# A change to a kernel

A Trainium2 kernel in raw Bass. Each change is traced through the code before it is run; then its result is given, and at the end why.

## The inputs

From the reference program:

~~~python
D_MODEL = 1024
BATCH = 1
SEQ = 256
DEPTH = 2
GRID_W = 64
HEAD_DIM = 64
NORM_EPS = 1e-6
RW_HEADS = 8
RW_DIM = RW_HEADS * HEAD_DIM
DECAY_RANK = 64
ICLR_RANK = 64
GATE_RANK = 128
RWKV_GN_EPS = 64e-5
RW_IN = 3 * RW_DIM + DECAY_RANK + ICLR_RANK + GATE_RANK
ATT_HEADS = 8
ATT_KV_HEADS = 2
ATT_DIM = ATT_HEADS * HEAD_DIM
ATT_KV_DIM = ATT_KV_HEADS * HEAD_DIM
ATT_IN = ATT_DIM + 2 * ATT_KV_DIM
Q_BLOCK = 128
ROPE_THETA = 10000.0
E_IN = RW_IN + ATT_IN
GLA_HEADS = 4
GLA_DK = D_MODEL // 2
GLA_DV = D_MODEL
GLA_DKH = GLA_DK // GLA_HEADS
GLA_DVH = GLA_DV // GLA_HEADS
GLA_GATE_RANK = 16
GLA_GATE_NORM = 16.0
GLA_CHUNK = 64
O_IN = 2 * GLA_DK + GLA_DV + GLA_GATE_RANK + GLA_DV
D_FF = 2816
N_EXPERTS = 8
TOP_K = 2
D_FF_EXPERT = 3584
MOE_BLOCK = 128
N_EVEN = (DEPTH + 1) // 2
N_ODD = DEPTH // 2
kernel_name = 'hybrid_rwkv7_gqa_gla_moe_encoder'
~~~

The reference program's inputs, by name, type and shape:

~~~text
x: float32 [1, 256, 1024]
e_norm1: float32 [1, 1024]
e_w_in: float32 [1, 1024, 2560]
e_shift_mu: float32 [1, 1792]
e_w0_f: float32 [1, 512]
e_w_up_f: float32 [1, 64, 512]
e_w0_b: float32 [1, 512]
e_w_up_b: float32 [1, 64, 512]
e_a0_f: float32 [1, 512]
e_a_up_f: float32 [1, 64, 512]
e_a0_b: float32 [1, 512]
e_a_up_b: float32 [1, 64, 512]
e_g_up: float32 [1, 128, 512]
e_k_k: float32 [1, 512]
e_k_a: float32 [1, 512]
e_r_k: float32 [1, 512]
e_gn_w: float32 [1, 512]
e_gn_b: float32 [1, 512]
e_q_norm: float32 [1, 64]
e_k_norm: float32 [1, 64]
e_w_out: float32 [1, 1024, 1024]
e_norm2: float32 [1, 1024]
e_ffn_gate: float32 [1, 1024, 2816]
e_ffn_up: float32 [1, 1024, 2816]
e_ffn_down: float32 [1, 2816, 1024]
o_norm1: float32 [1, 1024]
o_w_in: float32 [1, 1024, 3088]
o_gate_up_f: float32 [1, 16, 512]
o_gate_bias_f: float32 [1, 512]
o_gate_up_b: float32 [1, 16, 512]
o_gate_bias_b: float32 [1, 512]
o_out_norm: float32 [1, 256]
o_w_out: float32 [1, 1024, 1024]
o_norm2: float32 [1, 1024]
o_router: float32 [1, 1024, 8]
o_exp_gate: float32 [1, 8, 1024, 3584]
o_exp_up: float32 [1, 8, 1024, 3584]
o_exp_down: float32 [1, 8, 3584, 1024]
~~~

## The kernel

This version passes the check below. Parts that the changes do not touch are left out, as marked.

~~~python
import concourse.bass as bass
from concourse import mybir
from contextlib import ExitStack
import numpy as np
D, S = 1024, 256
P = 128
KT = D // P
TT = S // P
HD = 64
RW = 512
RT = RW // P
C = 64
# ... lines 13 to 17 left out
E = 8
FE = 3584
FET = FE // P
CAP = 96
# ... lines 22 to 25 left out
GROUP = 3
# ... lines 27 to 64 left out
W_LO = W_HI + 2 * GROUP * D
N_SCRATCH = W_LO + 2 * GROUP * D
TOP = 229344
# ... lines 68 to 71 left out
def program(nc, io):
# ... lines 73 to 76 left out
    mul, add, sub = ALU.mult, ALU.add, ALU.subtract
# ... lines 78 to 80 left out
    def sem(name):
        return ctx.enter_context(nc.semaphore(name))
    with ctx:
        ring = sb("ring", [P, RING, GROUP * D])
        xT = sb("xT", [P, KT, S])
# ... lines 86 to 91 left out
        ps = [ctx.enter_context(nc.psum_tensor(f"bank{i}", [P, 512], f32)) for i in range(8)]
# ... lines 93 to 101 left out
        def area(at, *shape):
            n = int(np.prod(shape))
            v = scratch[:, at:at + n]
            if len(shape) == 1:
                return v
            names = "abcde"[:len(shape)]
            return v.rearrange(f"p ({' '.join(names)}) -> p {' '.join(names)}", **dict(zip(names, shape)))
        def two(b, n=2):
            return ps[b][:, :].rearrange("p (a b) -> p a b", a=n)
        def parts(name, at, shape):
            return tuple(nc.alloc_sbuf_tensor_at(f"{name}_{part}", [P] + shape, f32r, offset=TOP - 4 * (N_SCRATCH - a))
                         for part, a in zip(("high", "low"), at))
        x_split = parts("x", (X_HI, X_LO), [KT, S])
        w_split = parts("w", (W_HI, W_LO), [2, GROUP * D])
        def high_part(dst, src):
            return nc.scalar.activation(dst, src, ACT.Copy)
        def low_part(dst, src, high):
            return nc.vector.tensor_tensor(dst, src, high.bitcast(f32), sub)
# ... lines 120 to 123 left out
        ident = cst("ident")
        consts_loaded, rest_loaded, x_loaded = sem("consts_loaded"), sem("rest_loaded"), sem("x_loaded")
        slot_loaded = [sem(f"slot_loaded{i}") for i in range(RING)]
        back_loaded = [sem(f"back_loaded{i}") for i in range(RING)]
        front_high, back_high, front_split, back_split = (sem(n) for n in ("front_high", "back_high", "front_split", "back_split"))
        tile_done = sem("tile_done")
        x_high_ready, x_split_ready = sem("x_high_ready"), sem("x_split_ready")
        dve_order, act_order = sem("dve_order"), sem("act_order")
        squares_ready, sum_ready, rstd_ready, xn_ready = (sem(n) for n in ("squares_ready", "sum_ready", "rstd_ready", "xn_ready"))
# ... lines 133 to 141 left out
        def load_group(sp, g, src):
# ... lines 143 to 146 left out
            else:
                sp.dma_start(ring[:, g % RING, 0:2 * D], src[:, 0:2 * D]).then_inc(slot_loaded[g % RING], 16)
                sp.dma_start(ring[:, g % RING, 2 * D:], src[:, 2 * D:]).then_inc(back_loaded[g % RING], 16)
# ... lines 150 to 161 left out
        def split_high(act, g, free=None):
# ... lines 163 to 165 left out
            for n in range(GROUP):
                high_part(piece(w_split[0], g % 2, n), piece(ring, g % RING, n)).then_inc(back_high if n == 2 else front_high, 1)
# ... lines 168 to 178 left out
        def x_high(act, src, pairs=range(4), ready=None):
            for j in pairs:
                if ready:
                    ready(j)
                high_part(x_split[0][:, 2 * j:2 * j + 2], src[:, 2 * j:2 * j + 2]).then_inc(x_high_ready, 1)
        def x_low(dve, m, src, pairs=range(4), before=0):
            for i, j in enumerate(pairs):
                dve.wait_ge(x_high_ready, 4 * m + before + i + 1)
                two_tiles = slice(2 * j, 2 * j + 2)
                low_part(x_split[1][:, two_tiles], src[:, two_tiles], x_split[0][:, two_tiles]).then_inc(x_split_ready, 1)
# ... lines 189 to 204 left out
        def norm_scale(dve, n, gain):
            dve.wait_ge(rstd_ready, n + 1)
            for k in range(KT):
                nc.vector.scalar_tensor_tensor(xn[:, k], xT[:, k], par(gain, k), rstd[:, :], mul, mul).then_inc(xn_ready, 1)
        def norm_scale_split(dve, n, gain, m):
            dve.wait_ge(rstd_ready, n + 1)
            for j in range(4):
                for k in (2 * j, 2 * j + 1):
                    nc.vector.scalar_tensor_tensor(xn[:, k], xT[:, k], par(gain, k), rstd[:, :], mul, mul).then_inc(xn_ready, 1)
# ... lines 214 to 228 left out
        x_transposed, xT_ready, proj_copied = (sem(n) for n in ("x_transposed", "xT_ready", "proj_copied"))
        with nc.Block(no_gpsimd_drain=True) as block:
            @block.sync
            def _(sp):
                for t in range(TT):
                    sp.dma_start(x_tok[:, t], io["x"][t * P:(t + 1) * P, :]).then_inc(x_loaded, 16)
                first = CONST["cos"][0]
                sp.dma_start(const[:, 0:first], io["const"][:, 0:first]).then_inc(consts_loaded, 16)
                sp.dma_start(param[:, :], io["param"]).then_inc(consts_loaded, 16)
                for g in range(RING):
                    load_group(sp, g, stream[g])
                    if g == 1:
                        sp.dma_start(const[:, first:], io["const"][:, first:]).then_inc(rest_loaded, 16)
                        sp.dma_start(small[:, :], io["small"]).then_inc(rest_loaded, 16)
                load_ahead(sp, G_IN0, G_IN0 + N_IN0 - 1)
            @block.tensor
            def _(pe):
# ... lines 246 to 275 left out
            def _(act):
                act.wait_ge(consts_loaded, 32)
                split_high(act, 0)
                norm_rstd(act, 0)
                x_high(act, xn, ready=xn_pair(act, 0))
                split_high(act, 1)
                for j in range(10):
                    g = (2 * j + 1) // GROUP + 2
                    if g < N_IN0 and g > (2 * j - 1) // GROUP + 2:
                        split_high(act, g, GROUP * (g - 1))
                    act.wait_ge(tile_done, 2 * j + 2)
                    if j < 7:
                        dst = proj[:, 2 * j:2 * j + 2, 1:S + 1]
                    elif j < 9:
                        dst = qk[:, 2 * (j - 7):2 * (j - 7) + 2]
                    else:
                        nc.scalar.activation(qk[:, 4], ps[j % 4][:, 0:S], ACT.Copy)
                        nc.scalar.activation(v_tok.rearrange("p t n -> p (t n)"), ps[j % 4][:, S:2 * S], ACT.Copy)
                        break
                    nc.scalar.activation(dst, two(j % 4), ACT.Copy).then_inc(proj_copied, 1)
            @block.vector
            def _(dve):
                dve.wait_ge(consts_loaded, 32)
                for j in range(4):
                    dve.wait_ge(x_transposed, j + 1)
                    nc.vector.tensor_copy(xT[:, 2 * j:2 * j + 2], two(j)).then_inc(xT_ready, 1)
                dve.wait_ge(xT_ready, 4)
                norm_squares(dve, 0, squares0)
                split_low(dve, 0)
                norm_scale_split(dve, 0, "e_norm1", 0)
                split_low(dve, 1)
                dve_then(dve, nc.vector.memset(proj[:, :, 0:1], 0.0))
                dve_then(dve, nc.vector.memset(proj[:, :, S + 1:S + 2], 0.0))
                for j in range(7):
                    g = (2 * j + 1) // GROUP + 2
                    if g < N_IN0 and g > (2 * j - 1) // GROUP + 2:
                        split_low(dve, g)
                    dve.wait_ge(proj_copied, j + 1)
                    pair = proj[:, 2 * j:2 * j + 2]
                    dve_then(dve, nc.vector.tensor_tensor(shift_sum, pair[:, :, 0:S], pair[:, :, 2:S + 2], add))
                    dve_then(dve, nc.vector.scalar_tensor_tensor(shift_sum, shift_sum, 0.5, pair[:, :, 1:S + 1], mul, sub))
                    for i in range(2):
                        dve_then(dve, nc.vector.scalar_tensor_tensor(shifted[2 * j + i], shift_sum[:, i], par("mu", 2 * j + i),
                                                                     pair[:, i, 1:S + 1], mul, add))
# ... lines 320 to 323 left out
        (qk_sq_ready, qk_sum_ready, qk_rstd_ready, qk_normed, rotated, rope_ready, scores_ready, max_ready, exp_ready,
         probs_ready, probs_turned, turned_copied, heads_ready, heads_copied) = (
            sem(n) for n in ("qk_sq_ready", "qk_sum_ready", "qk_rstd_ready", "qk_normed", "rotated", "rope_ready", "scores_ready",
# ... lines 327 to 330 left out
        A, R, B, K = (area(at, 2, RT, S) for at in (A_, R_, B_, K_))
# ... lines 332 to 347 left out
        (low_ready, ranks_ready, sig_ready, kk_sq_ready, kk_sum_ready, kk_floor_ready, kk_scale_ready, gate_done, gate_copied,
         run_ready, scales_ready, bonus_in, bonus_sum) = (
            sem(n) for n in ("low_ready", "ranks_ready", "sig_ready", "kk_sq_ready", "kk_sum_ready", "kk_floor_ready",
                             "kk_scale_ready", "gate_done", "gate_copied", "run_ready", "scales_ready", "bonus_in", "bonus_sum"))
        kk_sq, kk_scale = run[:, 0], run[:, 1]
        with nc.Block(no_gpsimd_drain=True) as block:
            @block.vector
            def _(dve):
# ... lines 356 to 372 left out
                nc.vector.tensor_tensor(rope_flat, rope_flat, sq_qk, add).then_inc(rope_ready, 1)
# ... lines 374 to 443 left out
            def _(act):
# ... lines 445 to 462 left out
                for n in range(2):
                    nc.scalar.activation(halves(gate, n), two(6 + n), ACT.Copy).then_inc(gate_copied, 1)
# ... lines 465 to 472 left out
                def copy_turned(u):
# ... lines 474 to 476 left out
                    nc.scalar.activation(probs_t[:, u % 2], two(4 + u % 2), ACT.Copy).then_inc(turned_copied, 1)
                def copy_heads(i):
                    act.wait_ge(heads_ready, 2 * i + 2)
                    nc.scalar.activation(yT[:, 4 + i], ps[6 + i % 2][:, 0:S], ACT.Copy).then_inc(heads_copied, 1)
# ... lines 481 to 501 left out
            def _(pe):
# ... lines 503 to 584 left out
        (grams_ready, grams_taken_dve, grams_taken_act, w_ready, w_copied, u_ready, u_copied, y_ready, y_taken, s_ready,
         state_ready) = (sem(n) for n in names)
        inverse_ready = [sem(f"inverse_ready{q}") for q in range(2)]
        product_ready = [sem(f"product_ready{q}") for q in range(2)]
        product_masked = [sem(f"product_masked{q}") for q in range(2)]
        blocks_ready = [sem(f"blocks_ready{q}") for q in range(2)]
# ... lines 591 to 607 left out
        with nc.Block(no_gpsimd_drain=True) as block:
            @block.tensor
            def _(pe):
# ... lines 611 to 709 left out
            def _(act):
                for s in range(0, NCH, 2):
                    for q in range(2):
                        o = slots[q]
                        for n, (name, bank) in enumerate((("MT", 1), ("Bt", 5), ("Kt", 6), ("Vt", 7))):
                            if name == "Vt" and s + q >= 2:
                                continue
                            act.wait_ge(grams_ready, gram_groups(s + q) + bank + 1)
                            if name == "MT":
                                act.wait_ge(grams_ready, gram_groups(s + q) + 3)
                                for d in range(2):
                                    last = nc.scalar.activation(o[name][:, RT * d:RT * (d + 1)], side_by_side(1 + d)[:, :, 0], ACT.Copy)
                            else:
                                last = nc.scalar.activation(o[name], bank8(bank), ACT.Copy)
                            last.then_inc(grams_taken_act, 1)
                    for r in (s, s + 1):
                        act.wait_ge(w_ready, r + 1)
                        nc.scalar.activation(W, bank8(4), ACT.Copy).then_inc(w_copied, 1)
                        act.wait_ge(u_ready, r + 1)
                        nc.scalar.activation(U, bank8(5), ACT.Copy).then_inc(u_copied, 1)
            @block.vector
            def _(dve):
# ... lines 732 to 742 left out
                for s in range(0, NCH, 2):
                    for q in range(2):
# ... lines 745 to 755 left out
                        nc.vector.tensor_tensor(o["XT"], o["XT"], eye, add).then_inc(inverse_ready[q], 1)
# ... lines 757 to 767 left out
                            nc.vector.tensor_tensor(dirs(slots[q]["P"]), dirs(bank8(4 * q)), both(f"level{LEVELS[n]}"), mul)\
# ... lines 769 to 787 left out
        (mean_ready, centred, var_ready, y_rstd_ready, gated) = (
            sem(n) for n in ("mean_ready", "centred", "var_ready", "y_rstd_ready", "gated"))
        with nc.Block(no_gpsimd_drain=True) as block:
            @block.tensor
            def _(pe):
                for n in range(2):
                    nc.tensor.matmul(ps[n][:, :], cst("headsum"), halves(yA, n), start=True, stop=True).then_inc(mean_ready, 1)
                for n in range(2):
                    pe.wait_ge(centred, n + 1)
                    nc.tensor.matmul(ps[2 + n][:, :], cst("headsum"), halves(y_sq, n), start=True, stop=True).then_inc(var_ready, 1)
            @block.scalar
            def _(act):
                split_high(act, G_OUT0)
                x_high(act, yT, (2, 3))
                for n in range(2):
                    act.wait_ge(var_ready, n + 1)
                    act_then(act, nc.scalar.activation(halves(y_rstd, n), two(2 + n), ACT.Ln, scale=1.0 / HD, bias=par("gn_eps")))
                for n in range(2):
                    nc.scalar.activation(halves(y_rstd, n), halves(y_rstd, n), ACT.Exp, scale=-0.5).then_inc(y_rstd_ready, 1)
                x_high(act, yT, (0, 1), lambda j: act.wait_ge(gated, j + 1))
            @block.vector
            def _(dve):
                for n in range(2):
                    dve.wait_ge(mean_ready, n + 1)
                    dve_then(dve, nc.vector.scalar_tensor_tensor(halves(yA, n), two(n), -1.0 / HD, halves(yA, n), mul, add))
                    nc.vector.tensor_tensor(halves(y_sq, n), halves(yA, n), halves(yA, n), mul).then_inc(centred, 1)
                split_low(dve, G_OUT0)
                x_low(dve, 1, yT, (2, 3))
                for n in range(2):
                    dve.wait_ge(y_rstd_ready, n + 1)
                    y = halves(yA, n)
                    dve_then(dve, nc.vector.tensor_tensor(y, y, halves(y_rstd, n), mul))
                    for i in (2 * n, 2 * n + 1):
                        dve_then(dve, nc.vector.tensor_scalar(yA[:, i], yA[:, i], par("gn_w", i), par("gn_b", i), mul, add))
                    dve_then(dve, nc.vector.tensor_tensor(y, y, halves(bonus, n), add))
                    nc.vector.tensor_tensor(y, y, halves(gate, n), mul).then_inc(gated, 1)
                for n in range(2):
                    x_low(dve, 1, yT, (n,), 2 + n)
        out_added = sem("out_added")
# ... lines 827 to 837 left out
        def add_out(dve, use, first_tile, squares):
            for n in range(4):
                dve.wait_ge(tile_done, first_tile + 2 * n + 2)
                x = xT[:, 2 * n:2 * n + 2]
                nc.vector.tensor_tensor(x, x, two(n), add).then_inc(out_added, 1)
                dve.wait_ge(out_added, 8 * use + n + 1)
# ... lines 844 to 848 left out
        (acc_zero, pair_done, silu_ready, product_done, hidden_high, hidden_ready, down_done) = (
            sem(n) for n in ("acc_zero", "pair_done", "silu_ready", "product_done", "hidden_high", "hidden_ready", "down_done"))
        with nc.Block(no_gpsimd_drain=True) as block:
            @block.sync
            def _(sp):
                load_ahead(sp, G_IN0 + N_IN0 - 1, G_FFN + FT)
            @block.tensor
            def _(pe):
# ... lines 857 to 886 left out
            def _(act):
                split_high(act, G_OUT0 + 1)
                split_high(act, G_OUT0 + 2, T_OUT0 + 3)
                def pair_high(j, i=0):
                    g = G_FFN + j
                    act.wait_ge(slot_loaded[g % RING], i * 16 + 16 * (g // RING + 1))
                    for n in range(2):
                        high_part(piece(w_split[0], g % 2, n), piece(ring, g % RING, n)).then_inc(front_high, 1)
                def down_high(j):
                    g = G_FFN + j
                    high_part(piece(w_split[0], g % 2, 2), piece(ring, g % RING, 2)).then_inc(back_high, 1)
                def hidden(t, j):
# ... lines 899 to 901 left out
                    high_part(hidden_split[0][:, j % 2], hidden_f[:, j % 2]).then_inc(hidden_high, 1)
# ... lines 903 to 922 left out
            def _(dve):
# ... lines 924 to 932 left out
                def down_low(t, j):
                    g = G_FFN + j
                    dve.wait_ge(back_high, t + (G_FFN + 1))
                    low_part(piece(w_split[1], g % 2, 2), piece(ring, g % RING, 2), piece(w_split[0], g % 2, 2)).then_inc(back_split, 1)
                def hidden(t, j):
# ... lines 938 to 940 left out
                    low_part(hidden_split[1][:, j % 2], hidden_f[:, j % 2], hidden_split[0][:, j % 2]).then_inc(hidden_ready, 1)
# ... lines 942 to 945 left out
                dve.wait_ge(out_added, 4)
# ... lines 947 to 958 left out
                for n in range(4):
                    x = xT[:, 2 * n:2 * n + 2]
                    nc.vector.tensor_tensor(x, x, two(n), add).then_inc(out_added, 1)
# ... lines 962 to 969 left out
        (gates_loaded, low1_ready, proj1_copied, low1_copied, z_ready, z_copied) = (
            sem(n) for n in ("gates_loaded", "low1_ready", "proj1_copied", "low1_copied", "z_ready", "z_copied"))
# ... lines 972 to 974 left out
        abs_ready, log_ready, run1_ready, scales1_ready, qk1_ready = (
            sem(n) for n in ("abs_ready", "log_ready", "run1_ready", "scales1_ready", "qk1_ready"))
# ... lines 977 to 980 left out
        with nc.Block(no_gpsimd_drain=True) as block:
            @block.sync
            def _(sp):
                sp.dma_start(gate_up, io["gate_up"]).then_inc(gates_loaded, 16)
                load_ahead(sp, G_FFN + FT, G_OUT1)
            @block.tensor
            def _(pe):
# ... lines 988 to 1028 left out
            def _(act):
# ... lines 1030 to 1034 left out
                nc.scalar.activation(low1[0:GRANK, :], ps[4][0:GRANK, 0:S], ACT.Copy).then_inc(low1_copied, 1)
# ... lines 1036 to 1071 left out
            def _(dve):
                dve.wait_ge(out_added, 8)
# ... lines 1074 to 1114 left out
        (outputs_zero, k1_turned, k1_copied, att_ready, att_taken, att_masked, add1_ready, states_ready, o_ready, o_sq_ready, o_rstd_ready,
         o_scaled, o_turned, mixed1) = (
            sem(n) for n in ("outputs_zero", "k1_turned", "k1_copied", "att_ready", "att_taken", "att_masked", "add1_ready", "states_ready", "o_ready",
                             "o_sq_ready", "o_rstd_ready", "o_scaled", "o_turned", "mixed1"))
        with nc.Block(no_gpsimd_drain=True) as block:
            @block.vector
            def _(dve):
# ... lines 1122 to 1137 left out
                for s in range(3):
                    for n in range(4):
# ... lines 1140 to 1143 left out
                        if s == 0:
                            nc.vector.tensor_tensor(new, two(4 + n), scale, mul).then_inc(states_ready, 1)
# ... lines 1146 to 1164 left out
            def _(act):
                for n in range(4):
                    act.wait_ge(k1_turned, n + 1)
                    nc.scalar.activation(K_tok[:, n // 2, n % 2], ps[2 + n][:, :].rearrange("p (h n) -> p h n", h=GH), ACT.Copy)\
                        .then_inc(k1_copied, 1)
                for t in range(TT):
                    for h in range(GH):
                        act.wait_ge(o_ready, 2 * t + h // 2 + 1)
                        nc.scalar.activation(o_tok[:, t, h], ps[2 * t + h // 2][:, (h % 2) * S:(h % 2 + 1) * S], ACT.Square,
                                             accum_out=o_stats[:, 0, t, h:h + 1]).then_inc(o_sq_ready, 1)
                for t in range(TT):
                    act.wait_ge(o_sq_ready, GH * TT)
                    act_then(act, nc.scalar.activation(o_stats[:, 1, t], o_stats[:, 0, t], ACT.Ln, scale=1.0 / (2 * P), bias=par("eps")))
                for t in range(TT):
                    nc.scalar.activation(o_stats[:, 1, t], o_stats[:, 1, t], ACT.Exp, scale=-0.5).then_inc(o_rstd_ready, 1)
                split_high(act, G_OUT1)
                x_high(act, yT, ready=lambda j: act.wait_ge(mixed1, j + 1))
            @block.tensor
            def _(pe):
                pe.wait_ge(qk1_ready, 2)
                for t in range(TT):
                    for d in range(2):
                        for h in range(GH):
                            for b in range(2):
                                c = slice((2 * t + b) * C, (2 * t + b + 1) * C)
                                last = nc.tensor.matmul(bank8(t)[C * b:C * (b + 1), GH * d + h], K1[:, d, h, c], Q1[:, d, h, c], start=True, stop=True)
                    last.then_inc(att_ready, 1)
                for n in range(4):
                    for h in range(GH):
                        last = nc.tensor.transpose(ps[2 + n][:, h * P:(h + 1) * P], K1[:, n % 2, h, (n // 2) * P:(n // 2 + 1) * P], ident)
# ... lines 1195 to 1213 left out
                for s in range(3):
                    for n in range(4):
                        d = n // 2
                        c = s if d == 0 else NCH - 1 - s
                        rows = slice(C * (c % 2), C * (c % 2 + 1))
# ... lines 1219 to 1229 left out
                for t in range(TT):
                    for j in range(GH):
                        pe.wait_ge(o_scaled, GH * t + j + 1)
                        for v in range(2):
                            last = nc.tensor.transpose(ps[4 + j][:, v * S + t * P:v * S + (t + 1) * P], o_tok[:, t, j, v * P:(v + 1) * P], ident)
                        if t:
                            last.then_inc(o_turned, 1)
        w_moe = io["w_moe"].rearrange("e t p n -> (e t) p n")
        N_MOE = E * FET
        def load_front(sp, tile, g, split):
            sp.wait_ge(front_split, split)
            sp.dma_start(ring[:, g % RING, 0:2 * D], w_moe[bass.ds(tile, 1), :, 0:2 * D].rearrange("a p n -> (a p) n"))\
                .then_inc(slot_loaded[g % RING], 16)
        def load_back(sp, tile, g, split):
            sp.wait_ge(back_split, split)
            sp.dma_start(ring[:, g % RING, 2 * D:], w_moe[bass.ds(tile, 1), :, 2 * D:].rearrange("a p n -> (a p) n"))\
                .then_inc(back_loaded[g % RING], 16)
        def front_high_part(act, g, n, turns):
            if n == 0:
                act.wait_ge(slot_loaded[g % RING], (turns + (g // RING + 1)) * 16)
            high_part(piece(w_split[0], g % 2, n), piece(ring, g % RING, n)).then_inc(front_high, 1)
        def back_high_part(act, g, turns):
            act.wait_ge(back_loaded[g % RING], (turns + ((g - G_MOE) // RING + 1)) * 16)
            high_part(piece(w_split[0], g % 2, 2), piece(ring, g % RING, 2)).then_inc(back_high, 1)
        def front_low_part(dve, g, n, tiles):
            dve.wait_ge(front_high, tiles * 2 + (2 * g + n + 1))
            last = low_part(piece(w_split[1], g % 2, n), piece(ring, g % RING, n), piece(w_split[0], g % 2, n))
            if n:
                last.then_inc(front_split, 1)
        def back_low_part(dve, g, tiles):
            dve.wait_ge(back_high, tiles + (g + 1))
            low_part(piece(w_split[1], g % 2, 2), piece(ring, g % RING, 2), piece(w_split[0], g % 2, 2)).then_inc(back_split, 1)
        squares3 = area(0, KT, S)
        x_tok1 = area(0, TT, D)
        logits, top_idx_f = area(11264, TT, E), area(11280, TT, E)
        top = area(11296, TT, E)
        top_idx = sb("top_idx", [P, TT, E], u32)
        gap = area(11312, 4, TT)
        chosen, weight, hot = area(11328, TT, E), area(11344, TT, E), area(11360, 2, TT, E)
# ... lines 1269 to 1276 stand in the diff
                load_ahead(sp, G_OUT1, G_MOE)
                load_front(sp, RING, G_MOE + RING, G_MOE + 1)
                load_front(sp, RING + 1, G_MOE + RING + 1, G_MOE + 2)
                load_back(sp, RING, G_MOE + RING, G_MOE + 1)
            @block.tensor
# ... lines 1282 to 1287 stand in the diff
                        last = nc.tensor.matmul(ps[4][:, t * E:(t + 1) * E], xn[:, k, t * P:(t + 1) * P], sml("router")[:, k * E:(k + 1) * E],
# ... lines 1289 to 1294 stand in the diff
                pe.wait_ge(chosen_ready, 1)
                nc.tensor.matmul(ps[5][:, 0:E], cst("before"), chosen[:, 0], start=True, stop=True)
                nc.tensor.matmul(ps[5][:, E:2 * E], cst("ones"), chosen[:, 0], start=True, stop=False)
                nc.tensor.matmul(ps[5][:, E:2 * E], cst("before"), chosen[:, 1], start=False, stop=True)
                nc.tensor.matmul(ps[5][:, 2 * E:3 * E], cst("ones"), chosen[:, 0], start=True, stop=False)
                nc.tensor.matmul(ps[5][:, 2 * E:3 * E], cst("ones"), chosen[:, 1], start=False, stop=True).then_inc(ranks1_ready, 1)
            @block.scalar
            def _(act):
                split_high(act, G_OUT1 + 1)
                split_high(act, G_OUT1 + 2, T_OUT1 + 3)
                act.wait_ge(tile_done, T_OUT1 + 2 * GROUP)
                for n in range(2):
# ... lines 1307 to 1312 stand in the diff
                nc.scalar.activation(gap[:, 1], gap[:, 0], ACT.Exp).then_inc(gap_exp, 1)
                for n in range(4):
                    act.wait_ge(turned1, n + 1)
                    nc.scalar.activation(x_tok1[:, n // 2, (n % 2) * 512:(n % 2 + 1) * 512], ps[n][:, :], ACT.Copy).then_inc(tok1_copied, 1)
            @block.vector
            def _(dve):
# ... lines 1319 to 1327 left out
                dve.wait_ge(logits_ready, 1)
                dve_then(dve, nc.vector.tensor_copy(logits.rearrange("p t e -> p (t e)"), ps[4][:, 0:TT * E]))
# ... lines 1330 to 1333 left out
                nc.vector.tensor_tensor(gap[:, 0], top[:, :, 1], top[:, :, 0], sub).then_inc(gap_ready, 1)
# ... lines 1335 to 1337 left out
                nc.vector.tensor_tensor(chosen, hot[:, 0], hot[:, 1], add).then_inc(chosen_ready, 1)
                dve.wait_ge(gap_exp, 1)
                dve_then(dve, nc.vector.tensor_scalar(gap[:, 2], gap[:, 1], 1.0, None, add))
                dve_then(dve, nc.vector.reciprocal(gap[:, 2], gap[:, 2]))
                dve_then(dve, nc.vector.tensor_tensor(gap[:, 3], gap[:, 1], gap[:, 2], mul))
                for t in range(TT):
                    dve_then(dve, nc.vector.tensor_scalar(weight[:, t], hot[:, 0, t], gap[:, 2, t:t + 1], None, mul))
                    dve_then(dve, nc.vector.scalar_tensor_tensor(weight[:, t], hot[:, 1, t], gap[:, 3, t:t + 1], weight[:, t], mul, add))
                dve.wait_ge(ranks1_ready, 1)
                dve_then(dve, nc.vector.tensor_copy(rank.rearrange("p t e -> p (t e)"), ps[5][:, 0:2 * E]))
                dve_then(dve, nc.vector.tensor_copy(counts, ps[5][:, 2 * E:3 * E]))
                dve_then(dve, nc.vector.tensor_reduce(most, counts, AX, ALU.max))
                for p in range(PASSES):
# ... lines 1351 to 1369 stand in the diff
            def __init__(self, p):
                self.p, self.tiles0, self.e0 = p, N_MOE * p, E * p
                self.g0 = G_MOE + self.tiles0
        def all_passes(eng, body):
# ... lines 1374 to 1377 left out
        def moe_loads(sp, at):
# ... lines 1379 to 1387 left out
                for j in range(RING):
                    turn(i, j)
            for j in range(RING - 1):
                turn(N_MOE // RING - 1, j)
# ... lines 1392 to 1405 stand in the diff
                    for t in range(TT):
                        last = nc.tensor.matmul(ps[2 + n][:, (k % 4) * CAP:(k % 4 + 1) * CAP], x_tok1[:, t, k * P:(k + 1) * P],
                                                place_flat[:, bass.ds(e + t * E, 1)].rearrange("p a n -> p (a n)"),
                                                start=(t == 0), stop=(t == TT - 1))
                last.then_inc(gathered, 1)
            def pair_rows(t, rows):
                g = g0 + t
                w = tile_pair(g)
                for k in rows:
                    last = split_product(ps[4 + t % 2][0:CAP, 0:2 * P],  (slots_split[0][:, k], slots_split[1][:, k]),
# ... lines 1416 to 1418 left out
            def pair(e, at_tile, t, turned=True):
# ... lines 1420 to 1423 left out
                pair_rows(t, range(3, KT)).then_inc(pair_e_done, 1)
            def turn(e, at_tile, t):
                pe.wait_ge(hidden_e_ready, e * FET + at_tile + (tiles0 + t + 1))
                nc.tensor.transpose(ps[6 + t % 2][:, 0:CAP], hidden_e[0:CAP, t % 2], ident[0:CAP, 0:CAP]).then_inc(turned_e, 1)
            def down(e, at_tile, t, first=False):
                w = [piece(v, (g0 + t) % 2, 2) for v in w_split]
                pe.wait_ge(back_split, e * FET + at_tile + (g0 + t + 1))
                pe.wait_ge(turned_ready, e * FET + at_tile + (tiles0 + t + 1))
                for n in range(2):
                    last = split_product(ps[n][0:CAP, :], (turned_split[0][:, t % 2], turned_split[1][:, t % 2]),
                                   (w[0][:, n * 512:(n + 1) * 512], w[1][:, n * 512:(n + 1) * 512]), first, False, skip_group_check=True)
                last.then_inc(down_e_done, 1)
            def scatter(e, pieces):
# ... lines 1437 to 1445 stand in the diff
                    for t in range(1, RING + 1):
                        pair(e, i * RING, t + 1)
                        down(e, i * RING, t)
                for t in range(FET - RING + 1, FET - 1):
                    pair(e, 0, t + 1)
                    down(e, 0, t)
                if not last:
                    pe.wait_ge(back_copied, 4 * (p + 1))
                    gather(e + 1, 0)
                turn(e, 0, FET - 1)
                if not last:
                    gather(e + 1, 1)
                down(e, 0, FET - 1)
# ... lines 1459 to 1465 stand in the diff
                scatter(e, (2, 3))
                if not last:
                    down(e + 1, 0, 0, first=True)
            pe.wait_ge(placed, TT * (p + 1))
            if p:
                pe.wait_ge(x_added, 4 * e0)
            for n in range(2):
                gather(0, n)
# ... lines 1474 to 1483 stand in the diff
            expert(E - 1, True)
        def moe_activations(act, at):
            p, tiles0, e0, g0 = at.p, at.tiles0, at.e0, at.g0
            def gathered_high(e):
                for n in range(2):
                    act.wait_ge(gathered, e * 2 + (2 * e0 + n + 1))
                    high_part(slots_split[0][:, 4 * n:4 * n + 4], ps[2 + n][:, 0:4 * CAP].rearrange("p (a b) -> p a b", a=4))\
                        .then_inc(slots_high, 1)
            def step(e, i, t, front=True, back=True, gather=False):
                done = e * FET + i * RING + (tiles0 + t + 1)
                act.wait_ge(pair_e_done, done)
                nc.scalar.activation(silu_e[0:CAP, t % 2], ps[4 + t % 2][0:CAP, 0:P], ACT.Silu).then_inc(silu_e_ready, 1)
# ... lines 1496 to 1498 left out
                act.wait_ge(turned_e, done)
                high_part(turned_split[0][:, t % 2], ps[6 + t % 2][:, 0:CAP]).then_inc(turned_high, 1)
                if gather:
                    gathered_high(e + 1)
                if front:
                    front_high_part(act, g0 + t + 2, 1, turns)
                if back:
# ... lines 1506 to 1511 stand in the diff
                for t in range(1, RING):
# ... lines 1513 to 1519 stand in the diff
                act.wait_ge(down_e_done, tiles0 + 1)
                for n in range(2):
                    front_high_part(act, g0, n, 0)
                back_high_part(act, g0, 0)
                for n in range(2):
                    front_high_part(act, g0 + 1, n, 0)
            def back_copy(n):
                act.wait_ge(back_turned, 4 * p + n + 1)
                nc.scalar.activation(back[0:CAP, 2 * n:2 * n + 2], ps[2 + n % 2][0:CAP, :].rearrange("p (a b) -> p a b", a=2), ACT.Copy)\
                    .then_inc(back_copied, 1)
# ... lines 1530 to 1535 left out
            with act.Fori(0, E - 1) as e:
                expert(e, False)
            expert(E - 1, True)
        def moe_elementwise(dve, at):
            p, tiles0, e0, g0 = at.p, at.tiles0, at.e0, at.g0
            dve_then(dve, nc.vector.tensor_scalar(rank_p, rank, float(CAP * p), None, sub))
            for t in range(TT):
                slots_b = cst("slots").unsqueeze(1).to_broadcast([P, E, CAP])
# ... lines 1544 to 1553 stand in the diff
                for n in range(2):
                    dve.wait_ge(slots_high, e * 2 + (2 * e0 + n + 1))
                    low_part(slots_split[1][:, 4 * n:4 * n + 4], ps[2 + n][:, 0:4 * CAP].rearrange("p (a b) -> p a b", a=4),
                             slots_split[0][:, 4 * n:4 * n + 4]).then_inc(slots_ready, 1)
# ... lines 1558 to 1565 stand in the diff
                nc.vector.tensor_tensor(hidden_e[0:CAP, t % 2], silu_e[0:CAP, t % 2], ps[4 + t % 2][0:CAP, P:2 * P], mul)\
                    .then_inc(hidden_e_ready, 1)
                if front:
                    front_low_part(dve, g0 + t + 2, 0, e * FET + at_tile)
                if added is not None:
                    add_scattered(added, (0, 1))
                dve.wait_ge(turned_high, count)
                low_part(turned_split[1][:, t % 2], ps[6 + t % 2][:, 0:CAP], turned_split[0][:, t % 2]).then_inc(turned_ready, 1)
# ... lines 1574 to 1579 left out
            def expert(e, last):
                with dve.Fori(0, TURNS) as i:
                    for t in range(1, RING + 1):
                        step(e, i * RING, t)
                for t in range(1, RING):
# ... lines 1585 to 1591 stand in the diff
                    step(e + 1, 0, 0, added=e)
                add_scattered(e, (2, 3))
            if p:
                for n in range(2):
                    front_low_part(dve, g0, n, 0)
# ... lines 1597 to 1601 left out
            with dve.Fori(0, E - 1) as e:
                expert(e, False)
            expert(E - 1, True)
        with nc.Block(no_gpsimd_drain=True) as block:
            @block.sync
            def _(sp):
                all_passes(sp, moe_loads)
            @block.tensor
            def _(pe):
                all_passes(pe, moe_products)
            @block.scalar
            def _(act):
                all_passes(act, moe_activations)
# ... lines 1615 to 1639 stand in the diff
    def put(name, v):
        a, b = CONST[name]
        out[:, a:b] = v
    p = np.arange(P)
    put("ident", np.eye(P))
# ... lines 1645 to 1669 left out
    put("slots", np.arange(CAP)[None])
    put("experts", np.arange(E)[None])
# ... lines 1672 to 1676 left out
def _groups(tiles):
# ... lines 1678 to 1680 left out
    return np.ascontiguousarray(out.reshape(n, GROUP, P, D).transpose(0, 2, 1, 3)).reshape(n, P, GROUP * D)
def _hidden_groups(gate, up, down):
    n = gate.shape[1] // P
    pairs = np.stack([_tiles(gate).reshape(n, P, KT, P), _tiles(up).reshape(n, P, KT, P)], 3)
    return np.concatenate([pairs.reshape(n, P, 2 * D), down.reshape(n, P, D)], 2)
def _arrays(i):
# ... lines 1687 to 1711 left out
    puts("router", i["o_router"][0].reshape(KT, P, E).transpose(1, 0, 2).reshape(P, KT * E))
# ... lines 1713 to 1715 left out
    q = w0[:, RW_IN:RW_IN + ATT].reshape(D, 2, 4, HD).transpose(0, 2, 1, 3).reshape(D, ATT)
# ... lines 1717 to 1729 left out
def kernel(**inputs):
# ... lines 1731 to 1734 left out
    io = {n: nc.dram_tensor(f"in_{n}", a.shape, mybir.dt.float32, kind="ExternalInput").ap() for n, a in arrays.items()}
    io["out"] = nc.dram_tensor("out_y", (S, D), mybir.dt.float32, kind="ExternalOutput").ap()
# ... lines 1737 to 1739 left out
~~~

## The check

Each version is built for the chip and then run in the instruction-level simulator with its race detector on. The run must end, and the outputs must be finite and agree with the reference within bounds. A version can fail by a data race, a semaphore race, a deadlock, NaN or inf, wrong values, a read of memory that it has not written, or a refusal by the build. The simulator fills memory that was never written with NaN and refuses most reads of bytes that still belong to an earlier tile.

## Change 1, to the kernel above

~~~diff
--- before.py
+++ after.py
@@ -1269,8 +1269,10 @@
         rank, counts = area(11392, TT, E), area(11408, E)
         most = area(11416, 1)
         more = sb("more", [P, PASSES], i32)
-        (logits_ready, turned1, tok1_copied, gap_ready, gap_exp, chosen_ready, ranks1_ready, routed) = (
-            sem(n) for n in ("logits_ready", "turned1", "tok1_copied", "gap_ready", "gap_exp", "chosen_ready", "ranks1_ready", "routed"))
+        x_res = area(13504, TT, D)
+        (logits_ready, turned1, tok1_copied, gap_ready, gap_exp, chosen_ready, ranks1_ready, routed, res_turned, res_copied) = (
+            sem(n) for n in ("logits_ready", "turned1", "tok1_copied", "gap_ready", "gap_exp", "chosen_ready", "ranks1_ready", "routed",
+                             "res_turned", "res_copied"))
         with nc.Block(no_gpsimd_drain=True) as block:
             @block.sync
             def _(sp):
@@ -1282,6 +1284,11 @@
             def _(pe):
                 project_out(pe, G_OUT1, T_OUT1, 4)
                 norm_sum(pe, 3, squares3)
+                for n in range(4):
+                    pe.wait_ge(out_added, 8 + 2 * (n // 2) + 2)
+                    for k in range(4 * (n // 2), 4 * (n // 2) + 4):
+                        last = nc.tensor.transpose(ps[n][:, (k % 4) * P:(k % 4 + 1) * P], xT[:, k, (n % 2) * P:(n % 2 + 1) * P], ident)
+                    last.then_inc(res_turned, 1)
                 for t in range(TT):
                     for k in range(KT):
                         pe.wait_ge(xn_ready, 3 * KT + k + 1)
@@ -1289,6 +1296,7 @@
                                                 start=(k == 0), stop=(k == KT - 1))
                 last.then_inc(logits_ready, 1)
                 for n in range(4):
+                    pe.wait_ge(res_copied, n + 1)
                     for k in range(4 * (n % 2), 4 * (n % 2) + 4):
                         last = nc.tensor.transpose(ps[n][:, (k % 4) * P:(k % 4 + 1) * P], xn[:, k, (n // 2) * P:(n // 2 + 1) * P], ident)
                     last.then_inc(turned1, 1)
@@ -1307,6 +1315,9 @@
                     front_high_part(act, G_MOE, n, 0)
                 back_high_part(act, G_MOE, 0)
                 norm_rstd(act, 3)
+                for n in range(4):
+                    act.wait_ge(res_turned, n + 1)
+                    nc.scalar.activation(x_res[:, n % 2, (n // 2) * 512:(n // 2 + 1) * 512], ps[n][:, :], ACT.Copy).then_inc(res_copied, 1)
                 for n in range(2):
                     front_high_part(act, G_MOE + 1, n, 0)
                 act.wait_ge(gap_ready, 1)
@@ -1351,19 +1362,19 @@
                     last = nc.vector.tensor_scalar(more[:, p:p + 1], most, float(CAP * p), None, ALU.is_gt)
                 last.then_inc(routed, 1)
         place = area(2048, TT, E, CAP)
-        placed_weight = area(3584, TT, E, CAP)
         back = area(5120, E, S)
+        back_now = nc.alloc_sbuf_tensor_at("back_now", [P, S], f32r, offset=TOP - 4 * (N_SCRATCH - 3584))
         silu_e, hidden_e = area(7168, 2, P), area(7168 + 2 * P, 2, P)
-        y_slot = area(7680, D)
+        y_split = parts("y", (11456, 11456 + D), [D])
         slots_split = parts("slots", (9216, 9216 + KT * CAP), [KT, CAP])
         turned_split = parts("turned", (9216 + 2 * KT * CAP, 9216 + (2 * KT + 2) * CAP), [2, CAP])
         place_flat, back_flat = area(2048, TT * E, CAP), area(5120, E * S)
-        rank_p = area(11424, TT, E)
-        (placed, weights_placed, back_turned, back_copied, gathered, slots_high, slots_ready, pair_e_done, silu_e_ready, hidden_e_ready, turned_e,
-         turned_high, turned_ready, down_e_done, y_copied, scattered, x_added) = (
-            sem(n) for n in ("placed", "weights_placed", "back_turned", "back_copied", "gathered", "slots_high", "slots_ready", "pair_e_done",
-                             "silu_e_ready", "hidden_e_ready", "turned_e", "turned_high", "turned_ready", "down_e_done", "y_copied",
-                             "scattered", "x_added"))
+        rank_p, weight_flat = area(11424, TT, E), area(11344, TT * E)
+        (placed, back_turned, back_copied, gathered, slots_high, slots_ready, pair_e_done, silu_e_ready, hidden_e_ready, turned_e,
+         turned_high, turned_ready, down_e_done, y_high, y_split_ready, scattered, x_added) = (
+            sem(n) for n in ("placed", "back_turned", "back_copied", "gathered", "slots_high", "slots_ready", "pair_e_done",
+                             "silu_e_ready", "hidden_e_ready", "turned_e", "turned_high", "turned_ready", "down_e_done", "y_high",
+                             "y_split_ready", "scattered", "x_added"))
         TURNS = FET // RING - 1
         SCATTER_BANK = [2, 3, 7, 2]
         class Pass:
@@ -1392,14 +1403,13 @@
             load_back(sp, N_MOE - 1, at.g0 + RING - 1, at.g0 + N_MOE - RING)
         def moe_products(pe, at):
             p, tiles0, e0, g0 = at.p, at.tiles0, at.e0, at.g0
-            def turn_weights(n):
-                pe.wait_ge(weights_placed, TT * (p + 1))
+            def turn_places(n):
                 if n >= 2:
                     pe.wait_ge(back_copied, 4 * p + n - 1)
                 for e in (2 * n, 2 * n + 1):
                     for t in range(TT):
                         last = nc.tensor.transpose(ps[2 + n % 2][0:CAP, (e % 2) * S + t * P:(e % 2) * S + (t + 1) * P],
-                                                   placed_weight[:, t, e], ident)
+                                                   place[:, t, e], ident)
                 last.then_inc(back_turned, 1)
             def gather(e, n):
                 for k in range(4 * n, 4 * n + 4):
@@ -1437,9 +1447,11 @@
                 for r in pieces:
                     if r == 3:
                         pe.wait_ge(x_added, e * 4 + (4 * e0 + 1))
-                    for k in (2 * r, 2 * r + 1):
-                        last = nc.tensor.matmul(ps[SCATTER_BANK[r]][:, (k % 2) * S:(k % 2 + 1) * S], y_slot[0:CAP, k * P:(k + 1) * P],
-                                                back_flat[0:CAP, bass.ds(e * S, S)], start=True, stop=True)
+                    half, t = r // 2, r % 2
+                    pe.wait_ge(y_split_ready, e * 2 + (2 * e0 + half + 1))
+                    for n in range(2):
+                        last = nc.tensor.matmul(ps[SCATTER_BANK[r]][:, :], back_now[0:CAP, t * P:(t + 1) * P],
+                                                y_split[n][0:CAP, half * 512:(half + 1) * 512], start=(n == 0), stop=(n == 1))
                     last.then_inc(scattered, 1)
             def expert(e, last):
                 with pe.Fori(0, TURNS) as i:
@@ -1459,7 +1471,6 @@
                 if not last:
                     pe.wait_ge(slots_ready, e * 2 + (2 * e0 + 4))
                     pair(e + 1, 0, 0, turned=False)
-                pe.wait_ge(y_copied, e * 2 + (2 * e0 + 2))
                 scatter(e, (0, 1))
                 if not last:
                     pair(e + 1, 0, 1)
@@ -1474,10 +1485,10 @@
             pe.wait_ge(slots_ready, 2 * e0 + 2)
             pair(0, 0, 0, turned=False)
             for n in range(2):
-                turn_weights(n)
+                turn_places(n)
             pair(0, 0, 1)
             for n in range(2, 4):
-                turn_weights(n)
+                turn_places(n)
             down(0, 0, 0, first=True)
             with pe.Fori(0, E - 1) as e:
                 expert(e, False)
@@ -1506,6 +1517,8 @@
                     act.wait_ge(down_e_done, done)
                     back_high_part(act, g0 + t + 1, turns)
             def expert(e, last):
+                act.wait_ge(back_copied, 4 * (p + 1))
+                nc.scalar.activation(back_now[0:CAP, :], back_flat[0:CAP, bass.ds(e * S, S)], ACT.Copy)
                 with act.Fori(0, TURNS) as i:
                     for t in range(1, RING + 1):
                         step(e, i, t)
@@ -1513,7 +1526,8 @@
                     end = t == RING - 1
                     step(e, TURNS, t, front=not (last and t >= RING - 2), back=not (last and end), gather=end and not last)
                 act.wait_ge(down_e_done, e * FET + (tiles0 + FET + 1))
-                nc.scalar.activation(y_slot[0:CAP, 512:1024], ps[1][0:CAP, :], ACT.Copy).then_inc(y_copied, 1)
+                for n in range(2):
+                    high_part(y_split[0][0:CAP, n * 512:(n + 1) * 512], ps[n][0:CAP, :]).then_inc(y_high, 1)
                 if not last:
                     step(e + 1, 0, 0)
             if p:
@@ -1544,10 +1558,6 @@
                 dve_then(dve, nc.vector.tensor_tensor(place[:, t], slots_b, rank_p[:, t].unsqueeze(2).to_broadcast([P, E, CAP]), ALU.is_equal))
                 nc.vector.tensor_tensor(place[:, t], place[:, t], chosen[:, t].unsqueeze(2).to_broadcast([P, E, CAP]), mul)\
                     .then_inc(placed, 1)
-            dve.wait_ge(placed, TT * (p + 1))
-            for t in range(TT):
-                nc.vector.tensor_tensor(placed_weight[:, t], place[:, t], weight[:, t].unsqueeze(2).to_broadcast([P, E, CAP]), mul)\
-                    .then_inc(weights_placed, 1)
             if p == 0:
                 nc.vector.memset(area(11440, 1), 0.0).then_inc(down_e_done, 1)
             def gathered_low(e):
@@ -1558,8 +1568,10 @@
             def add_scattered(e, pieces):
                 for r in pieces:
                     dve.wait_ge(scattered, e * 4 + (4 * e0 + r + 1))
-                    x = xT[:, 2 * r:2 * r + 2]
-                    nc.vector.tensor_tensor(x, x, two(SCATTER_BANK[r]), add).then_inc(x_added, 1)
+                    half, t = r // 2, r % 2
+                    x = x_res[:, t, half * 512:(half + 1) * 512]
+                    nc.vector.scalar_tensor_tensor(x, ps[SCATTER_BANK[r]][:, :], weight_flat[:, bass.ds(e + t * E, 1)], x, mul, add)\
+                        .then_inc(x_added, 1)
             def step(e, at_tile, t, front=True, back=True, gather=False, added=None):
                 count = e * FET + at_tile + (tiles0 + t + 1)
                 dve.wait_ge(silu_e_ready, count)
@@ -1585,7 +1597,10 @@
                     end = t == RING - 1
                     step(e, TURNS * RING, t, front=not (last and t >= RING - 2), back=not (last and end), gather=end and not last)
                 dve.wait_ge(down_e_done, e * FET + (tiles0 + FET + 1))
-                nc.vector.tensor_copy(y_slot[0:CAP, 0:512], ps[0][0:CAP, :]).then_inc(y_copied, 1)
+                for n in range(2):
+                    dve.wait_ge(y_high, e * 2 + (2 * e0 + n + 1))
+                    half = slice(n * 512, (n + 1) * 512)
+                    low_part(y_split[1][0:CAP, half], ps[n][0:CAP, :], y_split[0][0:CAP, half]).then_inc(y_split_ready, 1)
                 if last:
                     add_scattered(e, (0, 1))
                 else:
@@ -1615,25 +1630,12 @@
             @block.vector
             def _(dve):
                 all_passes(dve, moe_elementwise)
-        y_tok = area(0, TT, D)
-        (result_turned, result_copied, stored) = (sem(n) for n in ("result_turned", "result_copied", "stored"))
+        stored = sem("stored")
         with nc.Block(no_gpsimd_drain=True) as block:
-            @block.tensor
-            def _(pe):
-                for n in range(4):
-                    for k in range(4 * (n % 2), 4 * (n % 2) + 4):
-                        last = nc.tensor.transpose(ps[n][:, (k % 4) * P:(k % 4 + 1) * P], xT[:, k, (n // 2) * P:(n // 2 + 1) * P], ident)
-                    last.then_inc(result_turned, 1)
-            @block.vector
-            def _(dve):
-                for n in range(4):
-                    dve.wait_ge(result_turned, n + 1)
-                    nc.vector.tensor_copy(y_tok[:, n // 2, (n % 2) * 512:(n % 2 + 1) * 512], ps[n][:, :]).then_inc(result_copied, 1)
             @block.sync
             def _(sp):
                 for t in range(TT):
-                    sp.wait_ge(result_copied, 2 * (t + 1))
-                    sp.dma_start(io["out"][t * P:(t + 1) * P, :], y_tok[:, t]).then_inc(stored, 16)
+                    sp.dma_start(io["out"][t * P:(t + 1) * P, :], x_res[:, t]).then_inc(stored, 16)
                 sp.wait_ge(stored, 32)
 def _const():
     out = np.zeros((P, N_CONST), np.float32)
~~~

### Trace

**Step 1. Hunks in order.**
- `x_res = area(13504, TT, D)`, words 13504–15551. Adds `res_turned`, `res_copied`.
- PE: four transpose groups of xT into banks 0–3; `turned1` transposes now wait on `res_copied`.
- ACT: four copies of banks 0–3 into `x_res`.
- Allocations: `placed_weight` and `y_slot` go; `back_now` (3584–3839, f32r), `y_split` (11456–13503) and `weight_flat` (11344–11359) come. `weights_placed`, `y_copied` become `y_high`, `y_split_ready`.
- `turn_places` transposes `place`. `scatter` uses `back_now` as stationary and `y_split` as moving, banks [2, 3, 7, 2].
- PE loses its `y_copied` wait.
- ACT `expert`: waits `back_copied`, fills `back_now`; later makes high parts of y.
- DVE: weighted placing goes; low parts of y added; `add_scattered` accumulates into `x_res` with the weight.
- The tail stores `x_res` directly.

**Step 2. Do the new transposes overwrite banks 0–3 before `add_out` has read them?** Groups n=0,1 wait `out_added >= 10`, groups n=2,3 wait 12. Earlier blocks bring the count to 8 (`dve.wait_ge(out_added, 8)`), and each add raises it by one after reading bank n. At 10, banks 0 and 1 and xT tiles 0–3 are finished; at 12, banks 2, 3 and tiles 4–7. Group 0 reads tiles 0–3, group 2 tiles 4–7. Closed by `8 + 2 * (n // 2) + 2`.

**Step 3. Layout and reuse.** Group n=3 puts tiles 4–7, token block 1, into bank 3; ACT stores it at `x_res[:, 1, 512:1024]`. This is the token-major residual. The later `turned1` group n waits `res_copied >= n + 1`, so bank n has been read. ACT performs these copies after `norm_rstd` and before `gap_ready`; PE issues the transposes after `norm_sum`. No wait here needs something later on both sides.

**Step 4. Space.** `y_split` ends at 11456 + 2048 = 13504, where `x_res` begins. Weight ends at 11360 and the memset word is 11440, both below 11456. `back_now` takes 256 of the words freed by `placed_weight`. The values of X_HI and W_HI are left out, so the upper border of `x_res` cannot be formed from the printed lines.

**Step 5. Are the products right?** `back_now` has slots on 96 partitions and 256 tokens. Piece r has half r//2 and token block r%2. The product `back_now[0:96, t*128:...]` transposed, times 512 columns of y, is [128 tokens, 512] in one bank. High then low use start on n=0 and stop on n=1. The 0/1 place values are exact, and the gate is applied per token by `weight_flat[:, e + t*E]`, the t,e order of `weight`. Unfilled slots have zero place columns. One PSUM tensor input and one SBUF tensor input satisfy the VectorE rule; the scalar is [P, 1].

**Step 6. Are banks 0 and 1 held until y is split?** ACT waits for all downs of expert e, then reads bank 0 and bank 1, each with a `y_high` increment. DVE reads bank n after `y_high >= 2e + 2e0 + n + 1`, so both engines are never in one bank together. PE's `down(e + 1, 0, 0, first=True)` follows `scatter(e, (2, 3))`, which waits for count 2e + 2e0 + 2. Closed by that wait. `y_split` itself is rewritten only after expert e+1's downs, which PE issues after the scatters, and MATMULs complete in program order.

**Step 7. Is `back_now` written before it is read?** For e=0, ACT waits `back_copied >= 4(p+1)`, then copies, with no increment of its own. Much later it issues `y_high`; DVE then raises `y_split_ready`; PE waits on it. ScalarE is a strict FIFO by the Trainium skill's PSUM page, and the increment belongs to a later activation of that queue. The first read follows the write along this chain.

**Step 8. Is `back_now` free when expert e+1 overwrites it?** There is a single buffer, no double slot. The readers for e are all four pieces of `scatter`. PE's tail of expert e=0 is:
`pair(1, 0, 0, turned=False)`, `scatter(0, (0, 1))`, `pair(1, 0, 1)`, `scatter(0, (2, 3))`, `down(1, 0, 0, first=True)`.
ACT's tail is: two high parts of y, `step(1, 0, 0)`, then in the next Fori trip `wait_ge(back_copied, 4 * (p + 1))` and the write of `back_now` for e=1.

What does `step(1, 0, 0)` wait for, with p=0 and FET=28? `done` is 28 + 0 + 0 + 1 = 29.
- `pair_e_done >= 29`: raised by `pair(1, 0, 0)`, before any scatter.
- `turned_e >= 29`: the turn of tile 0, issued by default in `pair(1, 0, 1)`, since the first pair has `turned=False`. This lies before `scatter(0, (2, 3))`.
- `down_e_done >= 29`: the memset gives 1 and the 28 downs of expert 0 give 29. It is therefore already met by `down(0, 0, 27)`, not by `down(1, 0, 0)`, which would give 30.
- `back_high_part` for tile 1 waits a load, which hangs on an earlier tile's split.

The `back_copied` wait asks for 4, reached before expert 0 began, so it holds nothing back.

**Step 9. Does DVE close the gap?** ACT's `turned_e` wait implies DVE's `hidden_e_ready`, issued before `add_scattered(0, (0, 1))`. Pieces 2 and 3 are added after `step(1, 0, 0, added=0)`. No printed ACT wait names `scattered` or `x_added`, and none needs a DVE event after pieces 2 and 3. Lines 1496–1498 of ACT's step are left out. Whatever they hold, PE issues `down(1, 0, 0)` and later work only after the scatters, and the printed counts reach only work before them.

So ACT's write of place e=1 into words 3584–3839 and PE's reads in pieces 2 and 3 of expert 0 are unordered. Piece 3 even waits for a DVE add, lengthening the window. If ACT wins, the second half of the model columns is scattered with the wrong expert's placement. The same happens at every e below 7. The engines are unsynchronized except by semaphores, so nothing else helps.

**Step 10. Remaining places.** Bank 2 for r=3 waits `x_added >= 4e + 4e0 + 1`, the read of r=0. Bank 7 is rewritten by `turn` for tile 1 of e+1, which waits `hidden_e_ready`, raised by DVE after pieces 2 and 3 are added. Removing `weights_placed` leaves `placed`, which PE waits for before gathering. The last block stores `x_res` without a wait; the old one likewise began on xT straight after the MoE block, so the block boundary orders it.

**Step 11. Forecast.** The banks, counts and arithmetic hold as far as printed. The riskiest new access is ACT's copy into the single `back_now`, and no line closes it against `scatter(e, (2, 3))`. A race detector should meet this at the first expert change; wrong values would only follow from it. Unseen scratch limits and the unseen step lines leave a small doubt. A data race is expected.

Verdict before the run: it fails with a data race (chance of passing: 10 in 100).

### Result

The version failed with a data race.

~~~text
RaceCondition: Single-core race (core 0)
WRITE(back_now_6143) without proper synchronization with prior op READ(back_now_6143) which is PE instruction #6018, but this WRITE is only synchronized with PE instructions through #6001.
Prior Instruction I-6949 :  PE Matmult out=[dt.float32@bank7_set:[[512, 128], [1, 512]]] in=[dt.float32r@y_low_6145_set+512:[[1024, 96], [1, 512]], dt.float32r@back_now_6143_set:[[256, 96], [1, 128]]] start_tensor_calc=False stop_tensor_calc=True tile_size=(128, 128) tile_position=(0, 0)  update:S[scattered]++1
Current Instruction I-8811 : ACT Activation out=[dt.float32r@back_now_6143_set:[[256, 96], [1, 256]]] in=[dt.float32@scratch_49_set:R[Activation_tmp_8809][[31744, 96], [1, 256]], 0, 1, 0] func=ActivationFunctionType.Copy 
~~~

## Trying a fix

Steps 8 and 9 found it. I-8811 is ACT's Copy into `back_now_6143`; PE #6018, I-6949, is a `scatter` product into `bank7`, piece r=2, and ACT is ordered only through #6001. ACT needs a wait on `scattered`; at the top of `expert` it covers a pass's first expert too.

~~~diff
--- before.py
+++ after.py
@@ -1519,4 +1519,5 @@
             def expert(e, last):
                 act.wait_ge(back_copied, 4 * (p + 1))
+                act.wait_ge(scattered, e * 4 + 4 * e0)
                 nc.scalar.activation(back_now[0:CAP, :], back_flat[0:CAP, bass.ds(e * S, S)], ACT.Copy)
                 with act.Fori(0, TURNS) as i:
~~~

Each expert raises `scattered` four times, so `4e + 4e0` means that every earlier reader of `back_now` has finished; for the very first expert it is 0. The new risk is deadlock, but what pieces 2 and 3 need from ACT, the y high parts and `step(e + 1, 0, 0)` included, is issued before this wait. Later increments follow the counted ones on PE. Later experts and the tail have not yet been seen to run, which leaves some doubt. Chance of passing: 88 in 100.

The patched version passed the check.

The run confirms that the race is gone and no other fault shows in the simulator; it was not run on a chip. The patch cures the fault and keeps the whole change. For a pass's first expert the wait adds nothing: `back_copied` already follows the previous pass's scatters. It gives up the overlap of ACT's Silu of tile 1 with pieces 2 and 3. The forecast's deadlock argument rests partly on the left-out body of `pair` and on the left-out lines of ACT's `step`.

## Why change 1 failed

A buffer that one engine refills may be rewritten only when that engine's waits, directly or through a chain of other waits, order the write after the other engine's last read of the old contents. The rule comes from the race message; the Trainium skill's overview page calls unsynchronized access to the same memory a real hazard, so a chip could scatter with the wrong expert's placement (not run). Before the change `scatter` read `back_flat` directly at `e * S`, and no copy of the placement was refilled per expert.

The trace in hindsight. The forecast was right, and the cause was the expected one. Steps 8 and 9 decided it and hold. The `turned_e` reading in step 8 rested on the left-out body of `pair`, and step 9 on ACT's left-out step lines; the message settles that nothing there orders the pair. The patched version keeps the `x_res` area, the banks and the final store without a wait, which settles the doubt of step 4 and bears out step 10's reading of the block boundary, as far as the simulator checks them.

To carry over. When a change adds a single-buffered copy refilled once per loop trip, compute whether the refilling engine's waits reach the last read of the previous trip. A wait whose count is already met by work issued before that last read does not order it.
